# A change to a kernel

A Trainium2 kernel in Tile. Each change is traced through the code before it is run; then its result is given, and at the end why.

## The inputs

From the reference program:

~~~python
D_MODEL = 2048
BATCH = 1
SEQ = 512
DEPTH = 1
HEAD_DIM = 128
N_Q_HEADS = 8
N_KV_HEADS = 2
Q_GROUP = N_Q_HEADS // N_KV_HEADS
ATTN_W = N_Q_HEADS * HEAD_DIM
KV_W = N_KV_HEADS * HEAD_DIM
Q_BLOCK = 128
ROPE_AXIS_DIM = HEAD_DIM // 2
ROPE_THETA = 10000.0
GRID_W = 64
CONV_W = D_MODEL // 2
CONV_K = 3
OFF_Q = 0
OFF_K = OFF_Q + ATTN_W
OFF_V = OFF_K + KV_W
OFF_CH = OFF_V + KV_W
OFF_CB = OFF_CH + CONV_W
OFF_CC = OFF_CB + CONV_W
OFF_GA = OFF_CC + CONV_W
OFF_GC = OFF_GA + D_MODEL
W_IN = OFF_GC + D_MODEL
PEER_HEADS = 8
PEER_N_KEYS = 128
PEER_N_EXPERTS = PEER_N_KEYS * PEER_N_KEYS
PEER_DK = 256
PEER_HALF = PEER_DK // 2
PEER_TOPK = 16
PEER_CHUNK = 128
PLE_DIM = 256
EPS = 1e-6
kernel_name = 'hybrid_gqa_shortconv_peer_encoder_block'
_drawn_inputs = setup_inputs
def setup_inputs(seed: int = 0) -> dict:
    key = jax.random.key(seed)
    ks = jax.random.split(key, 20)
    f32 = jnp.float32
    nrm = lambda k, shape, s: jax.random.normal(k, shape, f32) * s
    gain = lambda k, shape: 1.0 + 0.05 * jax.random.normal(k, shape, f32)
    return {
        'x': nrm(ks[0], (BATCH, SEQ, D_MODEL), 1.0),
        'p': nrm(ks[1], (DEPTH, BATCH, SEQ, PLE_DIM), 1.0),
        'g_mix': gain(ks[2], (DEPTH, D_MODEL)),
        'w_in': nrm(ks[3], (DEPTH, D_MODEL, W_IN), D_MODEL ** -0.5),
        'g_q': gain(ks[4], (DEPTH, HEAD_DIM)),
        'g_k': gain(ks[5], (DEPTH, HEAD_DIM)),
        'conv_w': nrm(ks[6], (DEPTH, CONV_K, CONV_W), CONV_K ** -0.5),
        'w_attn_out': nrm(ks[7], (DEPTH, ATTN_W, D_MODEL), ATTN_W ** -0.5),
        'w_conv_out': nrm(ks[8], (DEPTH, CONV_W, D_MODEL), CONV_W ** -0.5),
        'w_out': nrm(ks[9], (DEPTH, D_MODEL, D_MODEL), D_MODEL ** -0.5),
        'g_ffn': gain(ks[10], (DEPTH, D_MODEL)),
        'w_peer_q': nrm(ks[11], (DEPTH, D_MODEL, PEER_HEADS * PEER_DK), D_MODEL ** -0.5),
        'peer_sub_keys': nrm(ks[12], (DEPTH, PEER_HEADS, 2, PEER_N_KEYS, PEER_HALF), PEER_HALF ** -0.5),
        'peer_u': nrm(ks[13], (DEPTH, PEER_N_EXPERTS, D_MODEL), D_MODEL ** -0.5),
        'peer_v': nrm(ks[14], (DEPTH, PEER_N_EXPERTS, D_MODEL), PEER_HEADS ** -0.5),
        'g_ple': gain(ks[15], (DEPTH, D_MODEL)),
        'w_ple': nrm(ks[16], (DEPTH, PLE_DIM, D_MODEL), PLE_DIM ** -0.5),
        'w_ple_gate': nrm(ks[17], (DEPTH, D_MODEL, D_MODEL), D_MODEL ** -0.5),
    }
def setup_inputs(seed=0):
    import zlib
    import numpy as np
    out = dict(_drawn_inputs(seed))
    spreads = {}
    factors = {'g_q': 8.0, 'g_k': 7.56, 'g_ple': 6.606}
    for name, (base, spread) in spreads.items():
        noise = np.random.default_rng([zlib.crc32(name.encode()), seed]).standard_normal(out[name].shape)
        drawn = base * np.exp(spread * noise) if base else spread * noise
        out[name] = __import__('jax').numpy.asarray(drawn.astype(out[name].dtype))
    for name, factor in factors.items():
        out[name] = (out[name] * factor).astype(out[name].dtype)
    return out
~~~

## The kernel

This version passes the check below. Parts that the changes do not touch are left out, as marked.

~~~python
from contextlib import ExitStack
import numpy as np
import concourse.bass as bass
import concourse.tile as tile
from concourse import mybir
from concourse._compat import with_exitstack
F32 = mybir.dt.float32
F32R = mybir.dt.float32r
BF16 = mybir.dt.bfloat16
I32 = mybir.dt.int32
U32 = mybir.dt.uint32
AF = mybir.ActivationFunctionType
ALU = mybir.AluOpType
AX = mybir.AxisListType
P = 128
D = 2048
S = 512
NB = S // P
KC = D // P
# ... lines 20 to 27 left out
OFF_GA = OFF_CC + CONV_W
OFF_GC = OFF_GA + D
W_IN = OFF_GC + D
PH = 8
TOPK = 16
PLE = 256
EPS = 1e-6
GRID_W = 64
NE = 16384
# ... lines 37 to 52 stand in the diff
@with_exitstack
def block_kernel(ctx: ExitStack, tc: tile.TileContext, a, out):
    nc = tc.nc
    ctx.enter_context(tc.manual_schedule())
    def pool(name, bufs=1, **kw):
        return tc.tile_pool(name=name, bufs=bufs, **kw)
    cp = ctx.enter_context(pool("const"))
    wp = ctx.enter_context(pool("wts", side="right"))
    dp = ctx.enter_context(pool("dram", space=bass.MemoryType.DRAM))
    pp = ctx.enter_context(pool("psum", space=bass.MemoryType.PSUM))
    turn = [0]
    def bank(name, tag=None):
        if tag is None:
            tag = ("tp", "a", "o", "G")[turn[0] % 4]
            turn[0] += 1
        return pp.tile([P, 512], F32, name=name, tag=tag, bufs=2)
    class Stream:
        def __init__(self):
            self.items, self.loaded, self.parts, self.halves = [], 0, [], []
            self.used, self.share, self.turn = 0, 0, 0
        def add(self, w, k0, kn, n0, nn, raw=False, tile_of=None):
            self.items.append((w, k0, kn, n0, nn, raw, tile_of))
        def load(self, n=4):
            while self.loaded < min(len(self.items), self.used + n):
                w, k0, kn, n0, nn, raw, tile_of = self.items[self.loaded]
                t = tile_of() if tile_of else wp.tile([P, kn * nn], F32, name="wraw", tag="wraw", bufs=4)
                t = t.rearrange("p (k n) -> p k n", k=kn)
                nc.sync.dma_start(
                    t, w[k0 * P:(k0 + kn) * P, n0:n0 + nn].rearrange("(k p) n -> p k n", p=P))
                kp = kn if raw else 512 // nn
                first = len(self.parts)
                for k in range(0, kn, kp):
                    self.parts.append((t[:, k:k + kp, :], raw))
                self.halves.append((first, kp, kn))
                self.loaded += 1
        def split(self, upto):
            for i in range(getattr(self, "done", 0), min(upto + 1, len(self.parts))):
                t, raw = self.parts[i]
                if not raw:
                    sh = [P, t.shape[1], t.shape[2]]
                    h = wp.tile(sh, F32R, name="wh", tag="wh", bufs=4)
                    l = wp.tile(sh, F32R, name="wl", tag="wl", bufs=4)
                    nc.scalar.activation(h, t, AF.Copy)
                    self.turn = self.turn % 8 + self.share
                    (nc.gpsimd if self.turn >= 8 else nc.vector).tensor_sub(l, t, h.bitcast(F32))
                    self.parts[i] = ((h, l), raw)
                self.done = i + 1
        def next(self):
            self.load()
            first, kp, kn = self.halves[self.used]
            self.used += 1
            self.load()
            stream = self
            class Piece:
                def __getitem__(self, j):
                    i = first + j // kp
                    stream.split(i + AHEAD)
                    t, raw = stream.parts[i]
                    if raw:
                        return t[:, j % kp, :]
                    return t[0][:, j % kp, :], t[1][:, j % kp, :]
            return Piece()
    ws = Stream()
    wi = a["w_in"]
    def cols_f(w, kt, n0, raw=False):
        for k0 in range(0, kt, 4):
            ws.add(w, k0, 4, n0, 256, raw)
    def cols_t(w, kt, n0):
        for k0 in range(0, kt, 2):
            ws.add(w, k0, 2, n0, 512)
    for first in (True, False):
        for n in range(3 if first else 2):
            cols_t(wi, KC, n * 512)
        for p_ in range(4):
            for off in (OFF_CH, OFF_CC, OFF_CB):
                cols_f(wi, KC, off + 256 * p_, first)
        for p_ in range(8):
            cols_f(wi, KC, OFF_GA + 256 * p_)
            cols_f(wi, KC, OFF_GC + 256 * p_)
            cols_f(a["w_attn_out"], 8, 256 * p_)
            cols_f(a["w_conv_out"], 8, 256 * p_)
        for n in range(4):
            cols_t(a["w_out"], KC, n * 512)
        for h in range(PH):
            cols_f(a["w_peer_q"], KC, 256 * h, first)
    def mm3(ps, ah, al, bh, bl, first, last):
        nc.tensor.matmul(ps, ah, bh, start=first, stop=False)
        nc.tensor.matmul(ps, ah, bl, start=False, stop=False)
        nc.tensor.matmul(ps, al, bh, start=False, stop=last)
    ident = cp.tile([P, P], F32, name="ident")
    nc.gpsimd.memset(ident, 0.0)
    nc.gpsimd.affine_select(out=ident, in_=ident, compare_op=ALU.not_equal, fill=1.0, base=0,
                            pattern=[[-1, P]], channel_multiplier=1)
    def bcast(src, n):
        return bass.AP(tensor=src.tensor, offset=src.offset, ap=[[0, P], [1, n]])
    def rstd_of(ss, n, scale, dst, tmp_pool, nm):
        v = tmp_pool.tile([P, n], F32, name=nm + "v", tag="nt_v")
        r = tmp_pool.tile([P, n], F32, name=nm + "r", tag="nt_r")
        q = tmp_pool.tile([P, n], F32, name=nm + "q", tag="nt_q")
        nc.vector.tensor_scalar(v, ss, scale, EPS, op0=ALU.mult, op1=ALU.add)
        nc.scalar.activation(r, v, AF.Sqrt)
        nc.vector.reciprocal(r, r)
        nc.vector.tensor_mul(q, r, r)
        nc.vector.tensor_mul(q, q, v)
# ... lines 157 to 169 stand in the diff
                ahead.append(get(q4 + 2))
            pv = ps.rearrange("p (j t) -> p j t", t=P)
            hs = hT[:, q4 * 4:q4 * 4 + 4, b * P:(b + 1) * P]
            nc.scalar.activation(hs, pv, AF.Copy)
            late.append((lT[:, q4 * 4:q4 * 4 + 4, b * P:(b + 1) * P], pv, hs))
            if q4:
                l, p0_, h0_ = late.pop(0)
                nc.vector.tensor_sub(l, p0_, h0_.bitcast(F32))
        l, p0_, h0_ = late.pop(0)
        nc.vector.tensor_sub(l, p0_, h0_.bitcast(F32))
    xv = a["x"][0].rearrange("(b p) d -> b p d", p=P)
    TB = 2 * P
    TR = S - P
    u_t, v_t = a["peer_u"][0], a["peer_v"][0]
    x1d = dp.tile([2, P, D], F32, name="x1d")
    gd = dp.tile([16, P, P, 16], F32, name="gd")
    h2A, idxA, gateA, dots = {}, {}, {}, {}
    def block_tiles(p_, b):
        h2A[b] = p_.tile([P, D], F32, name=f"h2_{b}")
        idxA[b] = p_.tile([P, P], I32, name=f"idx{b}")
        gateA[b] = p_.tile([P, P], F32, name=f"gateA{b}")
        dots[b] = p_.tile([P, P], F32, name=f"dots{b}")
    def rows(nm="rows"):
        return rp.tile([P, D], F32, name=nm, tag="rows", bufs=NROWS)
    def tmp(shape, dt=F32, nm="t1"):
        return lt.tile([P] + shape, dt, name=nm, tag="t1", bufs=4)
    def tA_pair():
        return [lta.tile([P, KC, P], F32R, name="tA" + s, tag="tA" + s) for s in "HL"]
    class Bg:
        def __init__(self):
            self.gens, self.ahead, self.out, self.credit, self.pairs = [], [], 0, 0.0, False
        def add(self, g):
            self.gens.append(g)
# ... lines 203 to 232 left out
        def drain(self):
            while self.step():
                pass
    bg = Bg()
# ... lines 237 to 239 left out
    def u_steps(b):
        for k in range(P):
            t = []
            def issue(k=k, t=t):
                t.append(rows())
                gather(t[0], u_t, idxA[b][:, k:k + 1])
            def consume(k=k, t=t):
                nc.vector.scalar_tensor_tensor(t[0], t[0], 1.0, h2A[b], op0=ALU.mult, op1=ALU.mult,
                                               accum_out=dots[b][:, k:k + 1])
            yield 1, 2.95, issue, consume
    def v_steps(b):
        def start():
            nc.sync.dma_start(h2A[b], x1d[b])
            nc.scalar.activation(dots[b], dots[b], AF.Gelu)
            nc.vector.tensor_mul(dots[b], dots[b], gateA[b])
        late = []
        def add_late():
            while late:
                nc.vector.tensor_add(h2A[b], h2A[b], late.pop(0))
        k = 0
        while k < P:
            n = 2 if bg.pairs and k and k + 1 < P else 1
            t = []
            def issue(k=k, t=t, n=n):
                for i in range(n):
                    t.append(rows())
                    gather(t[i], v_t, idxA[b][:, k + i:k + i + 1])
            def consume(k=k, t=t, n=n):
                if k == 0:
                    start()
                h = [dots[b][:, k + i:k + i + 1] for i in range(n)]
                if n == 1:
                    add_late()
                    nc.vector.scalar_tensor_tensor(h2A[b], t[0], h[0], h2A[b], op0=ALU.mult, op1=ALU.add)
                else:
                    for i in range(2):
                        nc.scalar.activation(t[i], t[i], AF.Copy, scale=h[i])
                    nc.gpsimd.tensor_add(t[0], t[0], t[1])
                    add_late()
                    late.append(t[0])
            yield n, 2.95 * n, issue, consume
            k += n
    def w_out(srcs, xts, us):
        nb = len(xts)
        ssn = sm.tile([P, nb, 4], F32, name="ssn", tag="ssn")
        for n in range(4):
            pss = [bank("wo") for _ in range(nb)]
            ns = slice(n * 512, (n + 1) * 512)
# ... lines 288 to 295 left out
            for i in range(nb):
                nc.vector.tensor_add(xts[i][:, ns], pss[i], xts[i][:, ns])
                sq = tmp([512], BF16, "sq1")
# ... lines 299 to 301 left out
        nc.vector.reduce_sum(ssr, ssn, axis=AX.X)
# ... lines 303 to 307 left out
    io16 = cp.tile([P, TOPK], BF16, name="io16")
    nc.gpsimd.iota(io16, pattern=[[1, TOPK]], base=0, channel_multiplier=0,
# ... lines 310 to 313 left out
    def load_keys(kt):
        kt = kt.rearrange("p (q t) -> p q t", t=P)
        for q in range(8):
            kraw = tmp([2, P], nm="kraw")
            nc.sync.dma_start(kraw, a["peer_sub_keys"][0, q].rearrange("s n c -> n s c"))
            ps = bank("kt")
            for j in range(2):
                nc.tensor.transpose(ps[:, j * P:(j + 1) * P], kraw[:, j, :], ident)
            nc.scalar.activation(kt[:, q * 2:q * 2 + 2, :], ps[:, :256].rearrange("p (j t) -> p j t", t=P), AF.Copy)
        return kt
# ... lines 324 to 326 left out
        for vals, sc2, v16, i16 in chains:
            nc.vector.max_index(out=i16[:, 0:8], in_max=v16[:, 0:8], in_values=vals)
        for vals, sc2, v16, i16 in chains:
            nc.vector.match_replace(out=sc2, in_to_replace=v16[:, 0:8], in_values=vals, imm_value=-3.0e38)
        for vals, sc2, v16, i16 in chains:
            nc.vector.max(out=v16[:, 8:16], in_=sc2)
        for vals, sc2, v16, i16 in chains:
            nc.vector.max_index(out=i16[:, 8:16], in_max=v16[:, 8:16], in_values=sc2)
# ... lines 335 to 343 stand in the diff
                return lt.tile([P, nb] + shape, dt, name=n, tag=n, bufs=bufs)
            sv = t_([2, TOPK], F32, "sv")
            si = t_([2, TOPK], U32, "si")
            z = t_([2, P], F32, "z")
            rows_ = [[(hp[:, b, s, :], z[:, b, s, :], sv[:, b, s, :], si[:, b, s, :]) for b in range(nb)]
                     for s in range(2)]
            for r in (rows_ if nb > 1 else [rows_[0] + rows_[1]]):
                top16(r)
                yield
            sif = t_([2, TOPK], BF16, "sif")
            cand = t_([100], F32, "cand")
            z2 = t_([100], F32, "z2")
            tp = t_([3, TOPK], U32, "tp")
            for lo, hi, a0, a1, w in ((0, 48, 0, 3, 16), (48, 100, 3, 16, 4)):
                sh = [P, nb, a1 - a0, w]
                nc.vector.tensor_tensor(cand[:, :, lo:hi].rearrange("p n (a b) -> p n a b", b=w),
                                        sv[:, :, 0, a0:a1, None].to_broadcast(sh),
                                        sv[:, :, 1, None, 0:w].to_broadcast(sh), op=ALU.add)
            nc.vector.tensor_copy(sif, si)
            top16([(cand[:, b], z2[:, b], tv[:, b, h, :], tp[:, b, 0, :]) for b in range(nb)])
            yield
            nc.vector.tensor_single_scalar(tp[:, :, 1], tp[:, :, 0], 4, op=ALU.logical_shift_right)
            nc.vector.tensor_single_scalar(tp[:, :, 2], tp[:, :, 0], 2, op=ALU.logical_shift_right)
            pf = t_([3, TOPK], F32, "pf")
            nc.vector.tensor_copy(pf, tp)
            ab = t_([2, TOPK], BF16, "ab")
            nc.vector.scalar_tensor_tensor(ab[:, :, 0], pf[:, :, 2], -9.0, pf[:, :, 1], op0=ALU.add, op1=ALU.max)
            nc.vector.tensor_scalar(pf[:, :, 1], ab[:, :, 0], 12.0, 36.0, op0=ALU.mult, op1=ALU.min)
            nc.vector.scalar_tensor_tensor(pf[:, :, 2], ab[:, :, 0], 4.0, pf[:, :, 1], op0=ALU.mult, op1=ALU.add)
            nc.vector.tensor_sub(ab[:, :, 1], pf[:, :, 0], pf[:, :, 2])
            for s in range(2):
                eq = t_([TOPK, TOPK], BF16, "eq", 2)
                for b in range(nb):
                    nc.vector.tensor_tensor(eq[:, b], ab[:, b, s, :, None].to_broadcast([P, TOPK, TOPK]),
                                            io16[:, None, :].to_broadcast([P, TOPK, TOPK]), op=ALU.is_equal)
                nc.vector.tensor_tensor(eq, eq, sif[:, :, s, None, :].to_broadcast([P, nb, TOPK, TOPK]),
                                        op=ALU.mult)
                nc.vector.reduce_sum(self.ij[s][:, :, h * TOPK:(h + 1) * TOPK], eq, axis=AX.X)
                if s == 0:
                    yield
        def finish(self):
            nb = self.nb
            tvv = self.tv.rearrange("p b h k -> p (b h) k")
            gv = self.gate.rearrange("p b (h k) -> p (b h) k", k=TOPK)
            nc.vector.tensor_tensor(gv, tvv, tvv[:, :, 0:1].to_broadcast([P, nb * PH, TOPK]), op=ALU.subtract)
            gf = self.gate.rearrange("p b n -> p (b n)")
            nc.scalar.activation(gf, gf, AF.Exp)
            gs = lt.tile([P, nb * PH], F32, name="gs", tag="gs")
# ... lines 392 to 401 stand in the diff
                nc.scalar.activation(qB[:, s, :], psB[s][:, :TB], AF.Copy)
        yield
        pt = bank("qt", "tp")
        for s in range(2):
            nc.tensor.transpose(pt[:, s * P:(s + 1) * P], qA[:, s * P:(s + 1) * P], ident)
        qt = tmp([256], nm="qt")
        nc.scalar.activation(qt, pt[:, :256], AF.Copy)
        if psB:
            pk = bank("ks", "tp")
            for b in range(2):
                for s in range(2):
# ... lines 413 to 419 stand in the diff
            nc.tensor.matmul(pk[:, s * P:(s + 1) * P], qt[:, s * P:(s + 1) * P], keysT[:, 2 * h + s, :],
                             start=True, stop=True)
# ... lines 422 to 428 stand in the diff
                if next(g, 0) == 0:
                    run.remove(g)
        for h in range(PH):
            psA = bank("qA", "a")
            psB = [bank("qB", t) for t in ("o", "G")] if tB else None
            for k4 in range(4):
                w = ws.next()
                for j in range(4):
                    k = k4 * 4 + j
                    f, e = k == 0, k == KC - 1
                    if tB is None:
                        nc.tensor.matmul(psA[:, :256], tA[:, k, :], w[j], start=f, stop=e)
                    else:
                        mm3(psA[:, :256], tA[0][:, k, :], tA[1][:, k, :], *w[j], f, e)
                    if tB:
                        for s in range(2):
                            ns = slice(s * P, (s + 1) * P)
# ... lines 446 to 457 stand in the diff
        nc.vector.tensor_copy(gateA[b], sel.gate[:, 0, :])
        nc.vector.scalar_tensor_tensor(sel.ij[0][:, 0, :], sel.ij[0][:, 0, :], 128.0, sel.ij[1][:, 0, :],
                                       op0=ALU.mult, op1=ALU.add)
        nc.vector.tensor_copy(idxA[b], sel.ij[0][:, 0, :])
    emp = ctx.enter_context(pool("early", side="right"))
    block_tiles(emp, 0)
    rp = ctx.enter_context(pool("rows", side="right"))
    acts = ExitStack()
    actp = acts.enter_context(pool("act"))
    hR = [actp.tile([P, KC, TR], F32R, name="hR" + s) for s in "HL"]
# ... lines 468 to 473 left out
    h0 = [fp.tile([P, KC, P], F32R, name="h0" + s) for s in "HL"]
    conv0 = [fp.tile([P, 8, P], F32R, name="conv0" + s) for s in "HL"]
    attn0 = [fp.tile([P, 8, P], F32R, name="attn0" + s) for s in "HL"]
    kT = ap_.tile([P, NKV, S], F32, name="kT")
    vsb = ap_.tile([P, NB, KV_W], F32, name="vsb")
    cosT = ap_.tile([P, NB, HD], F32, name="cosT")
    sinT = ap_.tile([P, NB, HD], F32, name="sinT")
# ... lines 481 to 484 left out
    def tokens_by_512(blocks, us=0):
        pss = [bank("qkv") for _ in blocks]
        for kt in range(8):
# ... lines 488 to 495 left out
    with pool("p0", side="right") as p0:
# ... lines 497 to 510 left out
        def norm_x(b):
            sq = p0.tile([P, D], BF16, name="sq0")
            ss = sm.tile([P, 1], F32, name="ss0", bufs=2)
            rs = sm.tile([P, 1], F32, name="rs0", bufs=2)
# ... lines 515 to 526 left out
        ps = bank("cw")
# ... lines 528 to 531 left out
    for c in range(0, KC, 4):
        cs_ = slice(c, c + 4)
        nc.gpsimd.tensor_add(h0f[:, cs_, :P], h0[0][:, cs_, :].bitcast(F32), h0[1][:, cs_, :].bitcast(F32))
    nc.gpsimd.tensor_add(h0f[:, :, P:], hR[0][:, :, :HW_ - P].bitcast(F32), hR[1][:, :, :HW_ - P].bitcast(F32))
    def norm_rope(qp, x, nb, nh, b0, gi):
        n = nb * nh
        ss = sm.tile([P, n], F32, name="ssq", tag="ssq")
        rs = sm.tile([P, n], F32, name="rsq", tag="rsq")
# ... lines 540 to 561 left out
        ps = bank("qkt")
# ... lines 563 to 567 left out
    def att_steps(qT, nq):
        with pool("soft", side="right") as sp:
            PT, prev, avq = {}, [], []
            def finish(h, b, pr):
                ps = bank("ptt")
                for j in range(4):
                    nc.tensor.transpose(ps[:, j * P:(j + 1) * P], pr[:, j * P:(j + 1) * P], ident)
                if b == 0:
                    PT[h] = sp.tile([P, 4, nq * P], F32, name="PT", bufs=2)
                nc.scalar.activation(PT[h][:, :, b * P:(b + 1) * P],
                                     ps.rearrange("p (j t) -> p j t", t=P), AF.Copy)
                if b == nq - 1:
                    avq.append(h)
# ... lines 581 to 587 left out
            for h in range(NQ):
                for b in range(nq):
# ... lines 590 to 593 left out
                    pr = sp.tile([P, S], F32, name="pr", bufs=3)
# ... lines 595 to 611 left out
    def conv_pair(tiles, x, nt, kt, nm, us):
        pss = [bank(nm)[:, :nt] for _ in range(2)]
        for k4 in range(kt // 4):
            w = ws.next()
            for n in range(2):
                ns = slice(n * P, (n + 1) * P)
# ... lines 618 to 664 left out
        live = True
        for i, _ in enumerate(main):
# ... lines 667 to 701 left out
    ws.share = 4
    lts = ExitStack()
    lt = lta = lts.enter_context(pool("late0", side="right"))
    mA = tA_pair()
    prev = []
    def merged_T():
        for p_, m in prev:
# ... lines 709 to 711 left out
            pv = ps[:, :256].rearrange("p (j t) -> p j t", t=P)
# ... lines 713 to 716 left out
    for p_ in range(8):
        r = {}
        for nm, x, kt in (("ga", h0, KC), ("gc", h0, KC), ("ya", attn0, 8), ("yc", conv0, 8)):
# ... lines 720 to 733 left out
        nc.vector.tensor_add(r["ga"], r["ga"], r["gc"])
# ... lines 735 to 737 left out
    rs = w_out([(mA[0], mA[1], 0)], [h2A[0]], 0)
    nc.sync.dma_start(x1d[0], h2A[0])
    nc.vector.scalar_tensor_tensor(h2A[0], h2A[0], rs[:, 0:1], gffn, op0=ALU.mult, op1=ALU.mult)
    tA = lt.tile([P, KC, P], F32, name="tA", tag="tAH")
    for q4 in range(4):
        ps = bank("tp1")
# ... lines 744 to 748 left out
    sel = Sel(1)
    ws.share = WSR
    for _ in peer_q(tA, None, sel, 0):
# ... lines 752 to 787 left out
    with pool("mix2") as m2:
        for p_ in range(8):
            sg = {}
            for nm, xh, xl, kt in (("ga", hH, hL, KC), ("gc", hH, hL, KC), ("ya", attnH, attnL, 8),
                                   ("yc", convH, convL, 8)):
                pss = [bank(nm) for _ in range(2)]
                for k4 in range(kt // 4):
                    w = ws.next()
                    for n in range(2):
                        ns = slice(n * P, (n + 1) * P)
# ... lines 798 to 821 left out
    accB = [ac.tile([P, D], F32, name=f"accB{b}") for b in range(2)]
    block_tiles(ac, 1)
    mns = ExitStack()
    mn = mns.enter_context(pool("main"))
    pickT = [mn.tile([P, TB], F32, name=nm) for nm in ("iT", "jT", "gT", "niT")]
    def tB_pair():
        return [mn.tile([P, KC, TB], F32R, name="tB" + s, tag="tB" + s) for s in "HL"]
    lts = ExitStack()
    lta = lts.enter_context(pool("tA"))
    mA, mB = tA_pair(), tB_pair()
    for c in range(0, KC, 2):
        for dst, t0 in ((mA, 0), (mB, P)):
            t = mrg[:, c:c + 2, t0:t0 + dst[0].shape[2]]
            h = dst[0][:, c:c + 2, :]
            nc.scalar.activation(h, t, AF.Copy)
            nc.vector.tensor_sub(dst[1][:, c:c + 2, :], t, h.bitcast(F32))
    mrs.close()
    lt = lts.enter_context(pool("late", side="right"))
    nc.sync.dma_start(h2A[1], xv[1])
    for b in range(2):
        nc.sync.dma_start(accB[b], xv[2 + b])
    gffn = load_gffn(lt.tile([P, D], F32, name="gffn", tag="k8"))
    rs = w_out([(mA[0], mA[1], 0), (mB[0], mB[1], 0), (mB[0], mB[1], P)], [h2A[1]] + accB, BG1)
    nc.sync.dma_start(x1d[1], h2A[1])
    tA, tB = tA_pair(), tB_pair()
    for b in range(2):
        def quarter(q4, b=b):
            t = lt.tile([P, 512], F32, name="h2B", bufs=3)
            cs_ = slice(q4 * 512, (q4 + 1) * 512)
            nc.vector.scalar_tensor_tensor(t, accB[b][:, cs_], rs[:, 1 + b:2 + b], gffn[:, cs_],
                                           op0=ALU.mult, op1=ALU.mult)
            return t
        transposed(quarter, tB[0], tB[1], b, "tp1")
        bg(3.0)
# ... lines 856 to 875 stand in the diff
        lts.close()
        dn = dns.enter_context(pool("dense"))
        yield 1.0
        def one_hots(t0):
            oj = dn.tile([P, 4, P], F32, name="oj", tag="vraw", bufs=4)
            oi = dn.tile([P, 4, P], F32, name="oi", tag="vh" if t0 % 8 else "vl", bufs=2)
            for i in range(NACT):
                nc.scalar.activation(oi[:, i, :], io128, AF.Abs, bias=pickT[3][:, t0 + i:t0 + i + 1])
# ... lines 884 to 888 left out
            for i in range(NACT, 4):
                t = slice(t0 + i, t0 + i + 1)
                (nc.gpsimd if i == NACT else nc.vector).tensor_scalar(
                    oi[:, i, :], io128, pickT[0][:, t], pickT[2][:, t], op0=ALU.is_equal, op1=ALU.mult)
            return oj, oi
        nxt = [one_hots(4 * i) for i in range(3)]
        for tg in range(16):
            st = dn.tile([P, P, 16], F32, name="Gst", tag="G", bufs=2)
            for q in range(4):
                t0 = tg * 16 + q * 4
                oj, oi = nxt.pop(0)
                if t0 + 12 < TB:
                    nxt.append(one_hots(t0 + 12))
                ps = bank("Gp", "G")
                for i in range(4):
                    nc.tensor.matmul(ps[:, i * P:(i + 1) * P], oj[:, i, :], oi[:, i, :], start=True, stop=True)
                nc.scalar.activation(st[:, :, q * 4:q * 4 + 4].rearrange("p i t -> p t i"),
                                     ps.rearrange("p (t i) -> p t i", t=4), AF.Copy)
                yield 1.3
            nc.scalar.dma_start(gd[tg], st)
    dn = None
    NCH = NE // P
    LAG = LAGC
    uq, ga, hidp, gt = {}, {}, {}, {}
    uraw, vraw, vspl = {}, {}, {}
    def load_u(c):
        for s in range(2):
            t = wp.tile([P, D // 2], F32, name="uraw", tag="wraw", bufs=4)
            nc.sync.dma_start(t, u_t[c * P:(c + 1) * P, s * 1024:(s + 1) * 1024])
            uraw[c, s] = t
    def load_v(p_, q):
        t = dn.tile([P, 2, 512], F32, name="vraw", tag="vraw", bufs=4)
        nc.sync.dma_start(t, v_t[p_ * 256:(p_ + 1) * 256, q * 512:(q + 1) * 512].rearrange("(c p) d -> p c d", p=P))
        vraw[p_, q] = t
    def split_v(p_, q):
        t = vraw.pop((p_, q))
# ... lines 925 to 931 stand in the diff
        nc.sync.dma_start(t.rearrange("p g i t -> p g (i t)"),
                          gd[:, :, g8 * 8:(g8 + 1) * 8, :].rearrange("g j i t -> j g (i t)"))
        gt[g8] = t
    def T(c, q):
        ps = bank("tp", "tp")
        t = uraw[c, q // 2]
        for j in range(4):
            o = (q % 2) * 512 + j * P
            nc.tensor.transpose(ps[:, j * P:(j + 1) * P], t[:, o:o + P], ident)
        h = wp.tile([P, 4, P], F32R, name="uh", tag="wh", bufs=4)
        l = wp.tile([P, 4, P], F32R, name="ul", tag="wl", bufs=4)
        pv = ps.rearrange("p (j e) -> p j e", e=P)
        nc.scalar.activation(h, pv, AF.Copy)
        nc.vector.tensor_sub(l, pv, h.bitcast(F32))
        uq[c, q] = (h, l)
    def A(c, q, ps):
        h, l = uq.pop((c, q))
        for j in range(4):
            k = q * 4 + j
            mm3(ps, h[:, j, :], l[:, j, :], tB[0][:, k, :], tB[1][:, k, :], k == 0, k == KC - 1)
    def hid_of(c):
        i = c % 2
        if i == 0:
            hidp[c // 2] = [dn.tile([P, 2, TB], F32R, name="hid" + s, tag="hid" + s, bufs=3) for s in "HL"]
        h, l = hidp[c // 2]
        g = gt[c // 8][:, :, c % 8, :]
        t = ga.pop(c)
        nc.vector.tensor_mul(t.rearrange("p (g t) -> p g t", t=16), t.rearrange("p (g t) -> p g t", t=16), g)
        nc.scalar.activation(h[:, i, :], t, AF.Copy)
        nc.vector.tensor_sub(l[:, i, :], t, h[:, i, :].bitcast(F32))
    def V(p_, q):
        h, l = hidp[p_]
        vh, vl = vspl.pop((p_, q))
        for tb in range(2):
            ts_ = slice(tb * P, (tb + 1) * P)
            if p_ % 2 == 0:
                vps[tb] = bank("o", "o" if q % 2 else "G")
            ps = vps[tb]
            for i in range(2):
                mm3(ps, h[:, i, ts_], l[:, i, ts_], vh[:, i, :], vl[:, i, :],
                    p_ % 2 == 0 and i == 0, p_ % 2 == 1 and i == 1)
            if p_ % 2:
                o = accB[tb][:, q * 512:(q + 1) * 512]
                nc.vector.tensor_add(o, ps, o)
    vps = {}
    vq = [(2 * r + s, q) for r in range(NCH // 4) for q in range(4) for s in range(2)]
    vi = [0, 0]
    def v_load(n):
        for _ in range(n):
            if vi[0] < len(vq):
                load_v(*vq[vi[0]])
                vi[0] += 1
    def v_split():
        if vi[1] < len(vq):
            split_v(*vq[vi[1]])
# ... lines 987 to 998 stand in the diff
        if c + 1 < NCH:
            load_u(c + 1)
        if c < NCH and c % 2 == 0:
            pa = bank("a", "a").rearrange("p (c t) -> p c t", c=2)
        if c == LAG - 2:
            for _ in prep:
                pass
            ready = True
            bg.pairs = False
# ... lines 1008 to 1013 left out
        for q in range(4):
            if c < NCH:
                A(c, q, pa[:, c % 2, :])
            if c + 1 < NCH:
                T(c + 1, q)
            if not ready:
                dve += BGD
                while dve > 0:
                    dve -= next(prep, 100.0)
            if q == 0 and c >= LAG:
                d = c - LAG
                g = (d + 10) // 8
                if d % 8 == 6 and 1 < g < NCH // 8:
                    load_G(g)
                for i in {0: (d + 2, d + 3) if d else (), 1: (d + 3,), 2: (d + 3,), 3: ()}[d % 4]:
                    if i < NCH:
                        hid_of(i)
            if q % 2 == 1 and c >= LAG:
                v_load(1)
                v_split()
# ... lines 1034 to 1065 stand in the diff
            ps = bank("pt")
            for j in range(2):
                nc.tensor.transpose(ps[:, j * P:(j + 1) * P], pr[:, j * P:(j + 1) * P], ident)
            pv = ps[:, :256].rearrange("p (j t) -> p j t", t=P)
            bs = slice(b * P, (b + 1) * P)
            nc.scalar.activation(pT[0][:, :, bs], pv, AF.Copy)
# ... lines 1072 to 1078 stand in the diff
            h3 = lp.tile([P, D], BF16, name="sq3", bufs=2)
            nc.scalar.activation(h3, x2[b], AF.Square, accum_out=ss[:, i:i + 1])
        rstd_of(ss, nb, 1.0 / D, rs, sm, "n3")
        for i, b in enumerate(blocks):
            def quarter(q4, i=i, b=b):
                t = lp.tile([P, 512], F32, name="h3", bufs=3)
                cs_ = slice(q4 * 512, (q4 + 1) * 512)
                nc.vector.scalar_tensor_tensor(t, x2[b][:, cs_], rs[:, i:i + 1], gple[:, cs_],
                                               op0=ALU.mult, op1=ALU.mult)
                return t
            transposed(quarter, zH, zL, i, "tp3")
            bg(us)
        for n in range(4):
            ns = slice(n * 512, (n + 1) * 512)
            gts = [bank("gt") for _ in blocks]
            for k0 in range(0, KC, kn):
                w = ws.next()
                for j in range(kn):
                    k = k0 + j
                    for i in range(nb):
                        bs = slice(i * P, (i + 1) * P)
                        mm3(gts[i], zH[:, k, bs], zL[:, k, bs], *w[j], k == 0, k == KC - 1)
                bg(us)
                if n == 0 and k0 == 0 and nb > 1:
                    load_p()
            pw = [bank("pw") for _ in blocks]
# ... lines 1105 to 1111 stand in the diff
                nc.scalar.activation(sg, gts[i], AF.Sigmoid)
# ... lines 1113 to 1119 stand in the diff
_INS = ["x", "p", "g_mix", "w_in", "g_q", "g_k", "conv_w", "w_attn_out", "w_conv_out", "w_out",
        "g_ffn", "w_peer_q", "peer_sub_keys", "peer_u", "peer_v", "g_ple", "w_ple", "w_ple_gate"]
_FLAT = {"w_in", "w_attn_out", "w_conv_out", "w_out", "w_peer_q", "w_ple", "w_ple_gate",
         "g_mix", "g_q", "g_k", "g_ffn", "g_ple"}
def rope_tables():
    half = HD // 2
    pos = np.arange(S)
    inv = (np.float32(10000.0) ** (-np.arange(0, half, 2, dtype=np.float32) / np.float32(half))).astype(np.float32)
    row = (pos // GRID_W).astype(np.float32)[:, None] * inv[None, :]
    col = (pos % GRID_W).astype(np.float32)[:, None] * inv[None, :]
    ang = np.concatenate([row, row, col, col], axis=-1).astype(np.float32)
# ... lines 1131 to 1153 left out
~~~

## The check

Each version is built for the chip and then run in the instruction-level simulator with its race detector on. The run must end, and the outputs must be finite and agree with the reference within bounds. A version can fail by a data race, a semaphore race, a deadlock, NaN or inf, wrong values, a read of memory that it has not written, or a refusal by the build. The simulator fills memory that was never written with NaN and refuses most reads of bytes that still belong to an earlier tile. Tile gives a tile its slot at its first write; tiles of one tag take their slots in the order in which the code first writes them, while other ready work may be reordered; a deadlock over slots is found when the kernel is built.

## Change 1, to the kernel above

~~~diff
--- before.py
+++ after.py
@@ -37,16 +37,18 @@
 BGQ = 3.0
 WSR = 8
 BGA = 1.0
+EVP = 1
+BGE = 1.0
 EV0 = 2
 BG0 = 1.2
 BGP = 2.6
-BGU = 1.6
+BGU = 1.5
 BG1 = 2.6
 BG2 = 1.5
-BGD = 4.7
+BGD = 3.0
 WSH = 8
 PAIRS = 0
-LAGC = 8
+LAGC = 16
 AHEAD = 3
 NACT = 1
 NROWS = 4
@@ -157,13 +159,13 @@
         nc.vector.tensor_scalar(q, q, -0.5, 1.5, op0=ALU.mult, op1=ALU.add)
         nc.vector.tensor_mul(dst, r, q)
     sm = ctx.enter_context(pool("small"))
-    def transposed(src, hT, lT, b, nm):
+    def transposed(src, hT, lT, b, nm, tag=None):
         get = src if callable(src) else lambda q4: src[:, q4 * 512:(q4 + 1) * 512]
         ahead = [get(0), get(1)]
         late = []
         for q4 in range(4):
             s_ = ahead.pop(0)
-            ps = bank(nm)
+            ps = bank(nm, tag)
             for j in range(4):
                 nc.tensor.transpose(ps[:, j * P:(j + 1) * P], s_[:, j * P:(j + 1) * P], ident)
             if q4 + 2 < 4:
@@ -335,9 +337,9 @@
     class Sel:
         def __init__(self, nb):
             self.nb = nb
-            self.tv = lt.tile([P, nb, PH, TOPK], F32, name="tv", tag="tv")
-            self.ij = [lt.tile([P, nb, P], F32, name=f"ij{s}", tag=f"ij{s}") for s in range(2)]
-            self.gate = lt.tile([P, nb, P], F32, name="gate", tag="gate")
+            self.tv = lt.tile([P, nb, PH, TOPK], F32, name=f"tv{nb}")
+            self.ij = [lt.tile([P, nb, P], F32, name=f"ij{s}{nb}") for s in range(2)]
+            self.gate = lt.tile([P, nb, P], F32, name=f"gate{nb}")
         def head(self, h, hp):
             nb, tv = self.nb, self.tv
             def t_(shape, dt, n, bufs=1):
@@ -392,10 +394,10 @@
             nc.vector.reduce_sum(gs, gv, axis=AX.X)
             nc.vector.reciprocal(gs, gs)
             nc.vector.tensor_mul(gv, gv, gs[:, :, None].to_broadcast([P, nb * PH, TOPK]))
-    def scores(h, psA, psB, sel):
+    def scores(h, psA, psB, sel, hpB):
         qA = tmp([256], nm="qa")
         nc.scalar.activation(qA, psA[:, :256], AF.Copy)
-        hp = lt.tile([P, sel.nb, 2, P], F32, name="hp", tag="hp", bufs=2)
+        hp = lt.tile([P, 1, 2, P], F32, name="hp", tag="hp", bufs=2)
         if psB:
             qB = lt.tile([P, 2, TB], F32, name="qb", bufs=2)
             for s in range(2):
@@ -413,7 +415,9 @@
                     i = b * 2 + s
                     nc.tensor.matmul(pk[:, i * P:(i + 1) * P], qB[:, s, b * P:(b + 1) * P], keysT[:, 2 * h + s, :],
                                      start=True, stop=True)
-            nc.scalar.activation(hp[:, 1:].rearrange("p b s n -> p (b s n)"), pk, AF.Copy)
+            t = lt.tile([P, 4 * P], F32, name="hpo", tag="hpB", bufs=3)
+            nc.scalar.activation(t, pk, AF.Copy)
+            nc.sync.dma_start(hpB[h], t)
         yield
         pk = bank("ks", "tp")
         for s in range(2):
@@ -422,7 +426,7 @@
         nc.scalar.activation(hp[:, 0].rearrange("p s n -> p (s n)"), pk[:, :256], AF.Copy)
         yield
         yield from sel.head(h, hp)
-    def peer_q(tA, tB, sel, us):
+    def peer_q(tA, tB, sel, us, hpB=None):
         run = []
         def advance():
             for g in list(run):
@@ -446,12 +450,12 @@
                             mm3(psB[s][:, :TB], w[j][0][:, ns], w[j][1][:, ns], tB[0][:, k, :], tB[1][:, k, :], f, e)
                 advance()
                 bg(us)
-            run.append(scores(h, psA, psB, sel))
+            run.append(scores(h, psA, psB, sel, hpB))
             advance()
         def rest():
             while run:
                 advance()
-                yield 3.0
+                yield 2.0
         return rest()
     def finish_A(b, sel):
         sel.finish()
@@ -856,20 +860,96 @@
     nc.vector.scalar_tensor_tensor(h2A[1], h2A[1], rs[:, 0:1], gffn, op0=ALU.mult, op1=ALU.mult)
     transposed(h2A[1], tA[0], tA[1], 0, "tp1")
     keysT = load_keys(lt.tile([P, D], F32, name="keysT", tag="k8"))
-    sel = Sel(3)
+    selA, selB = Sel(1), Sel(2)
+    hpB = dp.tile([PH, P, 4 * P], F32, name="hpB")
     ws.share = WSH
     bg.pairs = PAIRS > 1
-    sel_rest = peer_q(tA, tB, sel, BG2)
+    sel_rest = peer_q(tA, tB, selA, BG2, hpB)
+    bg.drain()
     dns = ExitStack()
+    def ple_stream(blocks, kn=2, tile_of=None):
+        s = Stream()
+        s.share = 8
+        for n in range(4):
+            for k0 in range(0, KC, kn):
+                s.add(a["w_ple_gate"], k0, kn, n * 512, 512, False, tile_of)
+            s.add(a["w_ple"], 0, 2, n * 512, 512)
+        return s
+    ov = out[0].rearrange("(b p) d -> b p d", p=P)
+    def embed0():
+        ws = ple_stream([0])
+        ws.load()
+        zH, zL = tA_pair()
+        gple = lt.tile([P, D], F32, name="gple", tag="k8")
+        nc.sync.dma_start(gple, bcast(a["g_ple"], D))
+        pr = tmp([PLE], nm="praw")
+        nc.sync.dma_start(pr, a["p"][0, 0, 0:P, :])
+        x2 = h2A[0]
+        ssq = sm.tile([P, 4], F32, name="ss4")
+        ss = sm.tile([P, 1], F32, name="ss3", tag="ss3")
+        rs = sm.tile([P, 1], F32, name="rs3", tag="rs3")
+        for q in range(4):
+            sq = tmp([512], BF16, "sq1")
+            nc.scalar.activation(sq, x2[:, q * 512:(q + 1) * 512], AF.Square, accum_out=ssq[:, q:q + 1])
+        nc.vector.reduce_sum(ss, ssq, axis=AX.X)
+        rstd_of(ss, 1, 1.0 / D, rs, sm, "n3")
+        def quarter(q4):
+            t = lt.tile([P, 512], F32, name="h2B", bufs=3)
+            cs_ = slice(q4 * 512, (q4 + 1) * 512)
+            nc.vector.scalar_tensor_tensor(t, x2[:, cs_], rs, gple[:, cs_], op0=ALU.mult, op1=ALU.mult)
+            return t
+        transposed(quarter, zH, zL, 0, "tp3", "tp")
+        ps = bank("pt", "tp")
+        for j in range(2):
+            nc.tensor.transpose(ps[:, j * P:(j + 1) * P], pr[:, j * P:(j + 1) * P], ident)
+        pT = [tmp([2, P], F32R, nm) for nm in ("p0H", "p0L")]
+        pv = ps[:, :256].rearrange("p (j t) -> p j t", t=P)
+        nc.scalar.activation(pT[0], pv, AF.Copy)
+        nc.vector.tensor_sub(pT[1], pv, pT[0].bitcast(F32))
+        yield
+        for n in range(4):
+            ns = slice(n * 512, (n + 1) * 512)
+            gt_ = bank("gt", "o")
+            for kt in range(8):
+                w = ws.next()
+                for j in range(2):
+                    k = kt * 2 + j
+                    mm3(gt_, zH[:, k, :], zL[:, k, :], *w[j], k == 0, k == KC - 1)
+                yield
+            pw = bank("pw", "o")
+            w = ws.next()
+            for j in range(2):
+                mm3(pw, pT[0][:, j, :], pT[1][:, j, :], *w[j], j == 0, j == 1)
+            sg = lt.tile([P, 512], F32, name="h2B", bufs=3)
+            nc.scalar.activation(sg, gt_, AF.Sigmoid)
+            nc.vector.tensor_mul(sg, pw, sg)
+            nc.vector.tensor_add(sg, x2[:, ns], sg)
+            nc.sync.dma_start(ov[0][:, ns], sg)
+            yield
     def prepare():
         nonlocal dn
         yield from sel_rest
-        finish_A(1, sel)
+        finish_A(1, selA)
+        bg.add(u_steps(1))
+        bg.add(v_steps(1))
         yield 3.0
+        sel = selB
+        def load_hp(h):
+            t = lt.tile([P, 2, 2, P], F32, name="hpi", tag="hpB", bufs=3)
+            nc.sync.dma_start(t.rearrange("p b s n -> p (b s n)"), hpB[h])
+            return t
+        hps = [load_hp(h) for h in range(2)]
+        for h in range(PH):
+            if h + 2 < PH:
+                hps.append(load_hp(h + 2))
+            for _ in sel.head(h, hps.pop(0)):
+                yield 2.2
+        sel.finish()
+        yield 2.0
         for b in range(2):
             ps = bank("pkt", "G")
             for i, t in enumerate((sel.ij[0], sel.ij[1], sel.gate)):
-                nc.tensor.transpose(ps[:, i * P:(i + 1) * P], t[:, 1 + b, :], ident)
+                nc.tensor.transpose(ps[:, i * P:(i + 1) * P], t[:, b, :], ident)
             for i in range(3):
                 nc.scalar.activation(pickT[i][:, b * P:(b + 1) * P], ps[:, i * P:(i + 1) * P], AF.Copy)
         nc.scalar.mul(pickT[3], pickT[0], -1.0)
@@ -925,7 +1005,7 @@
         h = dn.tile([P, 2, 512], F32R, name="vh", tag="vh", bufs=2)
         l = dn.tile([P, 2, 512], F32R, name="vl", tag="vl", bufs=2)
         nc.scalar.activation(h, t, AF.Copy)
-        nc.gpsimd.tensor_sub(l, t, h.bitcast(F32))
+        (nc.vector if p_ >= (NCH - LAG) // 2 and q % 2 else nc.gpsimd).tensor_sub(l, t, h.bitcast(F32))
         vspl[p_, q] = (h, l)
     def load_G(g8):
         t = dn.tile([P, 16, 8, 16], F32, name="G", tag="G", bufs=2)
@@ -987,12 +1067,16 @@
             vi[1] += 1
     prep = prepare()
     ready = False
+    for _ in range(4):
+        next(prep)
+    for i, _ in enumerate(embed0()):
+        if i % EVP == 0:
+            next(prep, None)
+        bg(BGE)
     load_u(0)
     for q in range(4):
         T(0, q)
         next(prep, None)
-    bg.add(u_steps(1))
-    bg.add(v_steps(1))
     pa, dve = None, 0.0
     bg.pairs = PAIRS > 0
     for c in range(NCH + LAG):
@@ -1034,32 +1118,29 @@
                 V(*vq[2 * (c - LAG) + q // 2])
             bg(BGU if ready else BG0)
         if c < NCH:
-            near = c % (LAG + 1) < 9
-            t = (mn if near else dn).tile([P, TB], F32, name="ga", tag="ga", bufs=9 if near else LAG - 8)
+            r = c % (LAG + 1)
+            if r < 9:
+                t = mn.tile([P, TB], F32, name="ga", tag="ga", bufs=9)
+            else:
+                t = h2A[0][:, (r - 9) * TB:(r - 8) * TB]
             nc.scalar.activation(t, pa[:, c % 2, :], AF.Gelu)
             ga[c] = t
     dns.close()
     mns.close()
-    ws = Stream()
-    for n in range(4):
-        cols_t(a["w_ple_gate"], KC, n * 512)
-        cols_t(a["w_ple"], 2, n * 512)
-    ws_last = Stream()
-    for n in range(4):
-        for k0 in range(0, KC, 4):
-            ws_last.add(a["w_ple_gate"], k0, 4, n * 512, 512, False, lambda: rows(nm="wrow"))
-        ws_last.add(a["w_ple"], 0, 2, n * 512, 512)
-    ov = out[0].rearrange("(b p) d -> b p d", p=P)
+    ws = ple_stream([2, 3])
+    ws.share = 0
+    ws_last = ple_stream([1], 4, lambda: rows(nm="wrow"))
+    ws_last.share = 4
     lp = ctx.enter_context(pool("ple"))
-    x2 = [h2A[0], h2A[1]] + accB
+    x2 = [None, h2A[1]] + accB
     gple = lp.tile([P, D], F32, name="gple")
     nc.sync.dma_start(gple, bcast(a["g_ple"], D))
     ws.load()
-    pT = [lp.tile([P, 2, S], F32R, name=nm) for nm in ("pTH", "pTL")]
+    pT = [lp.tile([P, 2, TR], F32R, name=nm) for nm in ("pTH", "pTL")]
     def load_p():
         prs = []
-        for b in range(NB):
-            pr = lp.tile([P, PLE], F32, name="praw", bufs=4)
+        for b in range(1, NB):
+            pr = lp.tile([P, PLE], F32, name="praw", bufs=3)
             nc.sync.dma_start(pr, a["p"][0, 0, b * P:(b + 1) * P, :])
             prs.append(pr)
         for b, pr in enumerate(prs):
@@ -1072,7 +1153,7 @@
             nc.vector.tensor_sub(pT[1][:, :, bs], pv, pT[0][:, :, bs].bitcast(F32))
     def embed(blocks, us, ws, kn):
         nb = len(blocks)
-        zH, zL = (lp.tile([P, KC, 3 * P], F32R, name=nm, tag=nm) for nm in ("zH", "zL"))
+        zH, zL = (lp.tile([P, KC, 2 * P], F32R, name=nm, tag=nm) for nm in ("zH", "zL"))
         ss = sm.tile([P, nb], F32, name="ss3", tag="ss3")
         rs = sm.tile([P, nb], F32, name="rs3", tag="rs3")
         for i, b in enumerate(blocks):
@@ -1105,7 +1186,7 @@
             w = ws.next()
             for j in range(2):
                 for i, b in enumerate(blocks):
-                    bs = slice(b * P, (b + 1) * P)
+                    bs = slice((b - 1) * P, b * P)
                     mm3(pw[i], pT[0][:, j, bs], pT[1][:, j, bs], w[j][0], w[j][1], j == 0, j == 1)
             for i, b in enumerate(blocks):
                 sg = lp.tile([P, 512], F32, name="sg3", bufs=3)
@@ -1113,7 +1194,7 @@
                 nc.vector.tensor_mul(sg, pw[i], sg)
                 nc.vector.tensor_add(x2[b][:, ns], x2[b][:, ns], sg)
                 nc.sync.dma_start(ov[b][:, ns], x2[b][:, ns])
-    embed([2, 3, 0], BGP, ws, 2)
+    embed([2, 3], BGP, ws, 2)
     bg.drain()
     ws_last.load()
     embed([1], 0, ws_last, 4)
~~~

### Trace

1. Hunks in order.
- Constants: `LAGC` 8→16, new `EVP`, `BGE`, pacing values.
- `transposed` takes a PSUM tag.
- `Sel` tiles are named per `nb`.
- `scores`: `hp` holds one block; B scores go PSUM→`hpo` (tag `hpB`, bufs 3)→DRAM `hpB[h]`.
- `peer_q` passes `hpB`.
- Main hunk: `selA`, `selB`, `bg.drain()`, `ple_stream`, `embed0` (tags `tAH/tAL`, `k8`, `t1`, `h2B`, `wraw/wh/wl`, banks `tp`, `o`); `prepare` reloads `hpB`.
- `split_v` engine choice.
- Four `next(prep)`, then `embed0` interleaved with `prep` and `bg`.
- `ga` ring: 9 `mn` slots plus 8 slices of `h2A[0]`.
- Final `embed` drops block 0; `pT`, `praw`, `zH/zL` shrink.

2. Is `keysT` still read after `gple` takes tag `k8` (bufs 1)? `peer_q` makes 4 `advance()` per head plus one after the append. `scores(7)` gets its first segment inside `peer_q`. `next(prep)` 1 runs the B matmuls on `keysT`; `next(prep)` 2 runs the A matmuls `keysT[:, 2 * h + s, :]`. Both precede `embed0`, so `gple` waits only on earlier instructions. `tA_pair()` likewise follows the last `mm3` on `tA` in `peer_q`.

3. How long is `prep`? `scores` has 3 yields; `head` with nb=1 has 3 (one `top16(r)`, one after `cand`, one at s==0); with nb=2 it has 4. `scores(7)` needs 7 advances, one already done, so `rest` yields 6. Then 1 after `finish_A`, 8×4=32 for the heads, 1 after `sel.finish()`. Yield 41 is the `yield 1.0` after `lts.close()` and the opening of `dn`.

4. Does `lts.close()` come while `embed0` still uses `lt`/`lta`? `embed0` yields 1 + 4×(8+1) = 37 times. With `EVP = 1`, `prep` advances 4+37 = 41 times. Call 41 follows the last `embed0` yield, which stands after the n=3 `dma_start(ov[0][:, ns], sg)`. Nothing follows that yield, so the close lands exactly after the last use. Scores 6 has 6 advances by the end of `peer_q` and finishes at call 1 without adding yields. The count fits with no margin.

5. Tag `t1` (bufs 4) in `embed0`. Order of first writes: `pr`, `sq`×4, `p0H`, `p0L`. Live earlier tiles: `qa`, `qt` of head 7 were consumed by calls 1–2. `pr` takes a slot and holds it until `nc.tensor.transpose(ps[...], pr[...])`, written after `transposed`. `sq` 0,1,2 take the other three. Does `sq` 3 need `pr`'s slot? The scheduler takes slots from a free pool; `sq` 0 is write-only apart from `accum_out`, so it is released on its own completion and `sq` 3 takes it. `p0H`, `p0L` then find free slots after the `pr` transposes. Under a fixed round-robin `sq` 3 would wait on the `pr` transpose, which sits on TensorE behind transposes that need `rs`, which needs `ssq[:, 3]`: a cycle. With free-pool allocation it closes. Which free slot a tile takes under `manual_schedule()`, the Trainium skill does not say.

6. `p0H/p0L` stay live through n=3. Other `t1` users meanwhile: `finish_A` and `head` use none in the printed lines; two slots remain anyway.

7. Tag `hpB` (bufs 3): `hpo` [P,512] f32 and `hpi` [P,2,2,128] f32 are both 2 KiB. Each `hpo` is freed by its store. Loads: h0,h1 first; at h=0 load 2 (three live), head 0 consumes one; at h=1 load 3 takes head 0's slot. All eight `hpB[h]` stores are issued by call 1, loads begin at call 8, and `hpB` is a pool tile, so the read waits on the write. Layout `i = b * 2 + s` matches `p (b s n)`.

8. `Sel` names. The first `Sel(1)` lived in pool `late0`; `selA` is in `late`, so `tv1` does not clash. `head` scratch tags are shared by nb=1 and nb=2 in sequence: head 7 of A ends at call 6, B starts at call 8. `finish_A` reads index 0; `pickT` reads `t[:, b, :]` of `selB`, all eight heads written.

9. Is `h2A[0]` complete before `embed0` reads it? `bg.drain()` runs the remaining `v_steps(0)`. With `PAIRS = 0`, n=1 and `late` stays empty, so all 128 terms are added. `u_steps(1)` is added after `finish_A(1, selA)` writes `idxA[1]`.

10. PSUM. `gt_` and `pw` hold both `o` slots; `qB` on `o` was copied in the first segment of `scores(7)`. `gt_` is freed by the Sigmoid, `pw` by `tensor_mul(sg, pw, sg)`, one PSUM input only. `pkt` uses `G`. Every group opens with `k == 0` or `j == 0`. `tp` tiles are drained by the `Copy` and the late `tensor_sub`.

11. `h2B` bufs 3 in `transposed`: get(0), get(1), then get(2) after the transposes of q4=0, get(3) after those of 1. At most three live. `rs` is [P,1], a legal scalar pointer. Tag `ss3`/`rs3` in `sm` is sized to the larger [P,2] later.

12. Stream in `embed0`: 36 items, each [P,1024] f32 = 4 KiB like other `wraw`; `kp = 512 // 512 = 1`, parts [P,1,512]. `next()` loads up to `used + 4`: at the first call item 4 is issued while items 0–3 hold four slots, item 0 unsplit. The split runs on ScalarE and GpSimd (`share = 8`), not on the sync queue, so the fifth load can wait there. But are the `gple` and `pr` loads ahead of it? They are issued before the first `next()`. Splits run `AHEAD = 3`: four `wh` live, bufs 4. The old stream is exhausted, and `load_u(0)` follows the last part.

13. `ga` ring of 17. c=9..16 map to columns 0..2047 of `h2A[0]`, 8×256 = 2048, in bounds. The writes follow `embed0`'s reads of `x2`. `ga[c]` is written at the end of trip c; `hid_of(i)` runs at d+16 with i ≤ d+3. i=2,3 at d=4 pattern gives 6,7; d=5 gives 8, d=6 gives 9, d=8 gives 10,11. Slot of c is rewritten at the end of trip c+17, d=c+1; `hid_of(c)` came at d ≤ c−2. Chunks 0–3 at d=0,1 depend on lines 1008–1013, left out; `ga[0]`'s slot is next wanted at trip 17. For `mn`: c=0..8 fill nine slots, c=17 needs one, freed by then; c=18..25 follow chunks 1..8.

14. `split_v`: `p_ >= 56` with odd q goes to VectorE, SBUF operands, legal. `dn` exists from call 41, before any `one_hots`.

15. Final part. `load_p` loads blocks 1..3 into three `praw` slots and enumerates 0..2 into `pT` width 384; `embed` reads `(b - 1) * P`. `x2[0] = None` is never indexed. `zH` of 256 covers two blocks. Output block 0 comes from `embed0`.

16. Space. `late` gains `hpB` 6 KiB and the second `Sel` set, loses 4 KiB on `hp` and a third of head scratch; roughly level. The total cannot be formed.

17. Weighing. No certain fault appears. Possible ones: a slot cycle on `t1` (step 5) and SBUF space, both at build. The riskiest new access is the Gelu write into `h2A[0][:, (r - 9) * TB:(r - 8) * TB]`, closed by the ring `c % (LAG + 1)` and the earlier `hid_of` reads. The version should pass.

Verdict before the run: it passes the check (chance of passing: 62 in 100).

### Result

The version passed the check.

## Why change 1 passed

A near version deadlocked:

~~~text
DeadlockException: Deadlock detected!
Tile gple_15978 (needed by I-15979, InstDMACopy from kernel.py::884) is waiting for a slot of tag 'k8' of pool 'late' (bufs=1); all of that tag's slots are held by keysT_13674.
If the tiles on a line above must be live at the same time, raise bufs= for their tag or give some of them another tag.
  line 1229, in kernel: with tile.TileContext(nc) as tc:
~~~

From that version to this one:

~~~diff
--- before.py
+++ after.py
@@ -1068,4 +1068,6 @@
     prep = prepare()
     ready = False
+    for _ in range(4):
+        next(prep)
     for i, _ in enumerate(embed0()):
         if i % EVP == 0:
~~~

The version holds because of the order on tag `k8` of pool `late`, which has one slot. The change makes `gple` in `embed0` share that tag with `keysT`. When `peer_q` returns, `scores` for head 7 has run only up to its first `yield`. Both groups of matmuls on `keysT[:, 2 * h + s, :]` are still unwritten, and they come at the first and second `next(prep)`. The loop `for _ in range(4): next(prep)` puts them ahead of `embed0`, so every reader of `keysT` precedes the write of `gple`.

The near version lacks that loop. Its first `embed0` segment writes the `gple` load, `quarter` on VectorE and the `transposed(quarter, zH, zL, 0, "tp3", "tp")` transposes on TensorE before any `next(prep)`. The message names `gple_15978` waiting for the `k8` slot held by `keysT_13674`. The cycle: `keysT` is released only after head 7's score matmuls, which write `bank("ks", "tp")`. Tiles of one tag are first written in code order, so these matmuls come after the `tp3` transposes on tag `tp`, and those need `quarter`, which reads `gple`.

The rule comes from the code and the message: a tile in a `bufs=1` tag gets its slot only when every reader of the holder can finish without it. The build found the cycle, so that version gave no program.

The same four advances bring `prep` to 4 + 37 = 41, the call that runs `lts.close()`. It comes just after the last store of `embed0`; a fifth advance would bring it before `embed0`'s last use of `lt`.

On a chip. No chip run of this version is shown, and a pass in the simulator leaves that open.

The trace in hindsight. Step 2 decided it; step 4's count of 41 recomputes. Step 13's "i=2,3 at d=4 pattern gives 6,7" is loosely worded but right: `(d + 2, d + 3)` gives 6,7 at d=4 and nothing at d=0. Step 12's counts hold: part i plus three ahead make four `wh` live. Step 16 is false in counting "the second `Sel` set" as a gain: `Sel(1)` and `Sel(2)` together hold the same three blocks as the old `Sel(3)`. Step 17 named the `ga` write as riskiest; the near run points at `k8`. The pass settles the `t1` cycle of step 5, which rested on a guess, step 13's left-out lines and step 16's space.

To carry over. When a change gives a new tile the tag of a one-slot tile that a suspended generator still reads, count the yields to see that the last reader of the old tile is written before the new tile's first write and its consumers.
